# A change to a kernel

A Trainium2 kernel in Tile for eight cores. Each change is traced through the code before it is run; then its result is given, and at the end why.

## The inputs

From the reference program:

~~~python
D_MODEL = 2048
BATCH = 1
SEQ = 256
DEPTH = 1
CHUNK = 64
Q_BLOCK = 128
HEAD_DIM = 128
N_SB_HEADS = 8
N_DIFF_HEADS = 4
SB_WIDTH = N_SB_HEADS * HEAD_DIM
DIFF_WIDTH = N_DIFF_HEADS * 2 * HEAD_DIM
D_MIX = SB_WIDTH + DIFF_WIDTH
IN_COLS = 3 * SB_WIDTH + 3 * DIFF_WIDTH
ROPE_THETA = 10000.0
N_GROUPS = 4
EXPERTS_PER_GROUP = 8
N_EXPERTS = N_GROUPS * EXPERTS_PER_GROUP
D_EXPERT = 512
TOP_K_INNER = 2
NORM_EPS = 1e-6
NEG_INF = -1e30
kernel_name = "hybrid_stickbreak_diffattn_hmoe"
_drawn_inputs = setup_float32
def setup_float32(seed: int = 0) -> dict:
    key = jax.random.key(0)
    ks = jax.random.split(key, 20)
    f32 = jnp.float32
    nrm = lambda k, shape, sc: (jax.random.normal(k, shape, f32) * sc)
    return {
        "x": nrm(ks[0], (BATCH, SEQ, D_MODEL), 1.0),
        "attn_norm_gain": 1.0 + nrm(ks[1], (DEPTH, D_MODEL), 0.02),
        "w_in": nrm(ks[2], (DEPTH, D_MODEL, IN_COLS), D_MODEL ** -0.5),
        "sb_norm_gain": 1.0 + nrm(ks[3], (DEPTH, HEAD_DIM), 0.02),
        "diff_lambda_q1": nrm(ks[4], (DEPTH, HEAD_DIM), 0.1),
        "diff_lambda_k1": nrm(ks[5], (DEPTH, HEAD_DIM), 0.1),
        "diff_lambda_q2": nrm(ks[6], (DEPTH, HEAD_DIM), 0.1),
        "diff_lambda_k2": nrm(ks[7], (DEPTH, HEAD_DIM), 0.1),
        "diff_subln_gain": 1.0 + nrm(ks[8], (DEPTH, 2 * HEAD_DIM), 0.02),
        "w_out": nrm(ks[9], (DEPTH, D_MIX, D_MODEL), D_MIX ** -0.5),
        "ffn_norm_gain": 1.0 + nrm(ks[10], (DEPTH, D_MODEL), 0.02),
        "w_group_router": nrm(ks[11], (DEPTH, D_MODEL, N_GROUPS), D_MODEL ** -0.5),
        "b_group_router": nrm(ks[12], (DEPTH, N_GROUPS), 0.01),
        "w_expert_router": nrm(ks[13], (DEPTH, D_MODEL, N_EXPERTS), D_MODEL ** -0.5),
        "b_expert_router": nrm(ks[14], (DEPTH, N_EXPERTS), 0.01),
        "w_gate": nrm(ks[15], (DEPTH, N_EXPERTS, D_MODEL, D_EXPERT), D_MODEL ** -0.5),
        "w_up": nrm(ks[16], (DEPTH, N_EXPERTS, D_MODEL, D_EXPERT), D_MODEL ** -0.5),
        "w_down": nrm(ks[17], (DEPTH, N_EXPERTS, D_EXPERT, D_MODEL), D_EXPERT ** -0.5),
        "final_norm_gain": 1.0 + nrm(ks[18], (D_MODEL,), 0.02),
    }
def setup_float32(seed=0):
    import zlib
    import numpy as np
    out = dict(_drawn_inputs(seed))
    spreads = {}
    factors = {'diff_lambda_q1': 3.294,
     'diff_subln_gain': 10.604,
     'b_group_router': 14.504,
     'b_expert_router': 22.578,
     'final_norm_gain': 8.046,
     'sb_norm_gain': 6.074,
     'ffn_norm_gain': 4.51}
    for name, (base, spread) in spreads.items():
        noise = np.random.default_rng([zlib.crc32(name.encode()), seed]).standard_normal(out[name].shape)
        drawn = base * np.exp(spread * noise) if base else spread * noise
        out[name] = __import__('jax').numpy.asarray(drawn.astype(out[name].dtype))
    for name, factor in factors.items():
        out[name] = (out[name] * factor).astype(out[name].dtype)
    return out
def setup_inputs():
    return {k: jnp.asarray(v).astype(jnp.bfloat16) for k, v in setup_float32(0).items()}
~~~

## The kernel

This version passes the check below. Parts that the changes do not touch are left out, as marked.

~~~python
import math
import numpy as np
import concourse.bass as bass
from concourse import mybir
# ... lines 5 to 10 stand in the diff
OP = mybir.AluOpType
AX = mybir.AxisListType
ET = mybir.EngineType
K = 1024
EPS = 1e-6
NEG = -1e30
GROUPS = [list(range(8))]
LAM_INIT = 0.8 - 0.6 * math.exp(-0.3 * 0)
NP = 2
def input_shard_spec():
# ... lines 21 to 25 left out
        "w_in": (None, None, "core_a"),
        "w_out": (None, None, c),
        "w_group_router": (None, c, None),
        "w_expert_router": (None, c, None),
    }
def _tables():
    half = 64
    inv = 1.0 / (10000.0 ** (np.arange(half, dtype=np.float32) / half))
    ang = inv[:, None].astype(np.float32) * np.arange(256, dtype=np.float32)[None, :]
# ... lines 35 to 41 stand in the diff
    V, A, G, PE, SP = nc.vector, nc.scalar, nc.gpsimd, nc.tensor, nc.sync
    pid = nc.partition_id()
    with (
        tc.tile_pool(name="sb", bufs=1) as wp,
        tc.tile_pool(name="ps", bufs=1, space=bass.MemoryType.PSUM) as pp,
        tc.tile_pool(name="dr", bufs=1, space=bass.MemoryType.DRAM) as dp,
        tc.manual_schedule(engines={ET.PE}),
    ):
        used = {}
# ... lines 51 to 57 stand in the diff
            cur[0] += n
            assert cur[0] <= 207 * K + 512, (name, cur[0] - 200 * K)
# ... lines 60 to 65 stand in the diff
            return bank("B", shape, dt, 2)
# ... lines 67 to 73 stand in the diff
        gains = D("gains", [128, 2, 16], BF)
        SP.dma_start(out=x_sb[:, 0], in_=ins["x"][0, 0:128, :])
        A.dma_start(out=gains[:, 0], in_=ins["attn_norm_gain"][0].rearrange("(p k) -> p k", p=128))
        SP.dma_start(out=x_sb[:, 1], in_=ins["x"][0, 128:256, :])
        A.preload_act_table_set("natural_log_exp_and_others")
        w_in = ins["w_in"][0].rearrange("(p k) c -> p k c", p=128)
        wqkv = [T(f"w_in{t}", [128, 16, 256], BF, (128 + 8 * t) * K) for t in range(3)]
        def load_qkv(t):
            SP.dma_start(out=wqkv[t][:], in_=w_in[:, :, bass.ds((pid % 4) * 256 + t * 1024, 256)])
# ... lines 83 to 85 left out
        for i, nm in enumerate(("q1", "k1", "q2", "k2")):
            SP.dma_start(out=lamt[:, i], in_=ins["diff_lambda_" + nm][0].partition_broadcast(128))
        cs = T("cs", [128, 2, 256], F32, 98 * K)
        SP.dma_start(out=cs[:], in_=nc.inline_tensor(_tables(), name="rope_tables")[:])
        load_qkv(2)
        hg = D("hg", [128, 3], BF)
        SP.dma_start(out=hg[:, 0:1], in_=ins["sb_norm_gain"][0].rearrange("(p k) -> p k", k=1))
        for t in range(2):
            SP.dma_start(out=hg[:, 1 + t : 2 + t], in_=ins["diff_subln_gain"][0, t * 128 : t * 128 + 128].rearrange("(p k) -> p k", k=1))
# ... lines 95 to 99 left out
        fgain = D("fgain", [128, 4, 128], BF)
# ... lines 101 to 110 left out
        def load_fgain():
            for c4 in range(4):
                SP.dma_start(
                    out=fgain[32 * c4 : 32 * c4 + 32],
                    in_=ins["final_norm_gain"][:].rearrange("(q c i) -> c q i", q=4, c=4)[c4].partition_broadcast(32),
                )
        epst = D("epst", [128, 1], F32)
        V.memset(epst[:], EPS)
        Z = D("Z", [128, 384], BF)
        V.memset(Z[:], 0.0)
        G.affine_select(out=Z[:], in_=Z[:], pattern=[[-1, 384]], compare_op=OP.not_equal, fill=1.0, base=128, channel_multiplier=1)
        idb = Z[:, 128:256]
        idf = D("idf", [128, 128], F32)
        V.memset(idf[:], 0.0)
        G.affine_select(out=idf[:], in_=idf[:], pattern=[[-1, 128]], compare_op=OP.not_equal, fill=1.0, base=0, channel_multiplier=1)
        onesb = D("onesb", [128, 128], BF)
        V.memset(onesb[:], 1.0)
        U = D("U", [128, 128], BF)
        G.affine_select(out=U[:], in_=onesb[:], pattern=[[1, 128]], compare_op=OP.is_gt, fill=0.0, base=0, channel_multiplier=-1)
        negones = T("negones", [128, 128], F32, 102 * K)
        V.memset(negones[:], -1.0)
        Ltri = T("Ltri", [128, 128], F32, 102 * K + 512)
        G.affine_select(out=Ltri[:], in_=negones[:], pattern=[[-1, 128]], compare_op=OP.is_ge, fill=0.0, base=0, channel_multiplier=1)
        bigneg = T("bigneg", [128, 128], BF, 103 * K)
# ... lines 135 to 144 stand in the diff
        B4 = D("B4", [128, 4, 32], F32)
        V.memset(B4[:], 0.0)
        for c4 in range(4):
            G.affine_select(out=B4[:], in_=B4[:], pattern=[[0, 4], [-1, 32]], compare_op=OP.not_equal, fill=1.0, base=-32 * c4, channel_multiplier=1)
        iot = D("iot", [128, NP * 32], F32)
        G.iota(iot[:], pattern=[[1, NP * 32]], base=1, channel_multiplier=0, allow_small_or_imprecise_dtypes=True)
        sel = D("sel", [128, 2, 32], BF)
        for tt in range(2):
            V.tensor_copy(sel[:, tt], Z[:, bass.ds(pid * 32 + (128 - tt * 128), 32)])
        gf = D("gf", [128, 2, 16], F32)
        V.tensor_copy(gf[:, 0], gains[:, 0])
# ... lines 156 to 162 stand in the diff
        bulk = []
        dep = mybir.DependencyInfo(mybir.DependencyClass.Sync, mybir.DependencyReason.DATA)
        def load(tile, src, units=2):
            i = SP.dma_start(out=tile, in_=src)
            if len(bulk) >= 4:
                tc.add_manual_dep(i.ins, bulk[-4].ins.name, dep, reason="pace")
            bulk.extend([i] * units)
        def load_gu(lst, src, nm, base, c):
            w = T(f"{nm}{c}", [128, 4, 2, 512], BF, (base + 8 * c) * K)
            load(w[:].rearrange("p e k f -> p e (k f)"), src[:, :, c * 1024 : c * 1024 + 1024])
# ... lines 173 to 182 stand in the diff
        rstd = T("rstd", [128, 2], F32, 112 * K + 64)
        for tt in range(2):
            A.activation(junk[:], x_sb[:, tt], AF.Square, accum_out=ssq[:, tt : tt + 1])
            for g in range(2):
                pt = pA([128, 8, 128], BF)
                for k in range(8):
                    tr(pt[:, k], x_sb[:, tt, 8 * g + k :: 16], idb)
                V.tensor_tensor(
                    xT[:, 8 * g : 8 * g + 8, tt * 128 : tt * 128 + 128],
                    pt[:],
                    gf[:, 0, 8 * g : 8 * g + 8].unsqueeze(2).to_broadcast([128, 8, 128]),
                    OP.mult,
                )
        A.activation(lnv[:], ssq[:], AF.Ln, scale=1.0 / 2048, bias=epst[:])
        A.activation(rstd[:], lnv[:], AF.Exp, scale=-0.5)
        psq = pA([128, 2, 256])
        psk = pA([128, 2, 256])
        psv = pA([128, 2, 256])
        for ps, w in ((psq, wqkv[0]), (psk, wqkv[1])):
            for ct in range(2):
                for k in range(16):
                    mm(ps[:, ct], w[:, k, ct * 128 : ct * 128 + 128], xT[:, k], start=k == 0, stop=k == 15)
        prb = pB([128, 2, 128])
        for tt in range(2):
            mm(prb[:, tt], rstd[:, tt : tt + 1].to_broadcast([128, 128]), idf[:], start=True, stop=True)
        rbq = T("rbq", [128, 256], F32, 113 * K)
        rbk = T("rbk", [128, 256], F32, 114 * K)
# ... lines 210 to 225 stand in the diff
        V.tensor_reduce(ls[:], lp[:], AX.X, OP.add)
        le = T("le", [128, 2], F32, 107 * K + 32)
        A.activation(le[:], ls[:], AF.Exp)
        nlam = T("nlam", [128, 1], F32, 107 * K + 64)
        V.tensor_tensor(nlam[:], le[:, 1:2], le[:, 0:1], OP.subtract)
        V.tensor_scalar(nlam[:], nlam[:], -LAM_INIT, None, OP.add)
        for c in range(8):
            load_gu(wgs, g_src, "wg", 0, c)
            if c == 1:
                load_small()
        V.tensor_copy(gf[:, 1], gains[:, 1])
        for t in range(2):
            V.tensor_scalar(wrf[:, t], wr[:, t], fgr[:, t : t + 1], None, OP.mult)
        for c in range(4):
            load_gu(wus, u_src, "wu", 64, c)
        cc_cm = tc.collective(
            replica_groups=GROUPS, shared_outs=[ag1[:], x2full[:], lrecv[:]], sems=3
        )
        cc = cc_cm.__enter__()
# ... lines 245 to 257 stand in the diff
                sp = T(f"sp{t}", [128, 384], F32, O + t * 3 * 512 * 2 + 1536)
                A.activation(ab[:], zz[:, 0:384], AF.Abs)
                A.activation(ab[:], ab[:], AF.Exp, scale=-1.0)
                A.activation(ab[:], ab[:], AF.Ln, bias=1.0)
                V.scalar_tensor_tensor(sp[:], zz[:, 0:384], 0.0, ab[:], OP.max, OP.add)
# ... lines 263 to 268 stand in the diff
                mm(zz[:, 0:384], Ltri[:], sp[:], start=False, stop=False, skip_group_check=True)
# ... lines 270 to 276 stand in the diff
                o = pA([128, 256])
                mm(o[:], v[:, 0, t * 128 : t * 128 + 128], aas[t][:, 0:256], start=True, stop=False, skip_group_check=True)
                mm(o[:, 128:256], v[:, 1, t * 128 : t * 128 + 128], aas[t][:, 256:384], start=False, stop=True, skip_group_check=True)
                sq = T(f"sq{t}", [128, 256], BF, O + t * 512)
                A.activation(sq[:], o[:], AF.Square)
                ms = pB([128, 256])
                mm(ms[:], onesb[:], sq[:], start=True, stop=True)
                rs = T(f"rs{t}", [128, 256], F32, O + 2 * K + t * K)
                A.activation(rs[:], ms[:], AF.Ln, scale=1.0 / 128, bias=epst[:])
# ... lines 286 to 313 stand in the diff
                V.tensor_reduce(mx[:], s[:], AX.X, OP.max, negate=True)
                e = T(f"e{qt}", [128, 2, w], F32, o0)
                sm = T(f"sm{qt}", [128, 2], F32, 107 * K + 128 + qt * 128)
                for i in range(2):
                    A.activation(e[:, i], s[:, i], AF.Exp, bias=mx[:, i : i + 1], accum_out=sm[:, i : i + 1])
                rc = T(f"rc{qt}", [128, 2], F32, 107 * K + 160 + qt * 128)
# ... lines 320 to 329 stand in the diff
                o = pA([128, 256])
                mm(o[:], v[:, 0, t * 128 : t * 128 + 128], aT[:, 0:256], start=True, stop=False, skip_group_check=True)
                mm(o[:, 128:256], v[:, 1, t * 128 : t * 128 + 128], aT[:, 256:384], start=False, stop=True, skip_group_check=True)
                sq = T(f"dsq{t}", [128, 256], BF, O + t * 512)
                A.activation(sq[:], o[:], AF.Square)
                os_.append(o)
                sqs.append(sq)
# ... lines 337 to 343 stand in the diff
            for t in range(2):
                V.scalar_tensor_tensor(mixed[:, t], os_[t][:], hg[:, 1 + t : 2 + t], rs[:], OP.mult, OP.mult)
        with tc.If(pid < 4) as cmp:
            stick()
        with cmp.Else():
            diff()
        cc.remote_dma_broadcast_einops(
            ag1[:].rearrange("p r t q -> p r (t q)"),
            mixed[:].rearrange("p t q -> p (t q)"),
            remote_sem=s1, repeat="R p f -> S p R f",
        )
        cc.wait_inc(s1, 16, acquire=[ag1[:]])
        px = pA([128, 2, 256])
        for tt in range(2):
            for k in range(16):
                mm(px[:, tt], ag1[:, k // 2, k % 2, tt * 128 : tt * 128 + 128], wo[:, k], start=k == 0, stop=k == 15)
# ... lines 360 to 363 left out
        for tt in range(2):
            V.tensor_tensor(x2f[:, tt], px[:, tt], xres[:, tt], OP.add)
            A.activation(x2b[:, tt], x2f[:, tt], AF.Copy)
        for tt in range(2):
            cc.remote_dma_broadcast_einops(x2full[:, tt], x2b[:, tt], remote_sem=s2, repeat="R p f -> S p R f")
        px2 = pA([128, 2, 256])
        for tt in range(2):
# ... lines 371 to 375 left out
        pl = pB([128, 2, 36])
        for tt in range(2):
            for c in range(2):
                mm(pl[:, tt], x2T[:, c, tt * 128 : tt * 128 + 128], wrf[:, c], start=c == 0, stop=c == 1)
        V.tensor_copy(lsend[:, :, 0:36], pl[:])
        cc.remote_dma_broadcast_einops(
            lrecv[:], lsend[:].rearrange("p t f -> p (t f)"), remote_sem=s3, repeat="R p f -> S p R f"
        )
        cc.wait_inc(s2, 32, acquire=[x2full[:]])
        cc.wait_inc(s3, 16, acquire=[lrecv[:]])
        cc_cm.__exit__(None, None, None)
        for c in range(4, 8):
            load_gu(wus, u_src, "wu", 64, c)
        load_fgain()
        R0 = 136 * K
        rcur = [R0]
        def R(name, shape, dt=F32):
            n = (int(np.prod(shape[1:])) * mybir.dt.size(dt) + 31) // 32 * 32
            o = rcur[0]
# ... lines 395 to 400 stand in the diff
        rst = R("rst", [128, 2, 1])
        A.activation(rl[:], L[:, :, 36:37], AF.Ln, scale=1.0 / 2048, bias=epst[:])
        A.activation(rst[:], rl[:], AF.Exp, scale=-0.5)
        lg = R("lg", [128, 2, 36])
        for tt in range(2):
            V.scalar_tensor_tensor(lg[:, tt], L[:, tt, 0:36], rst[:, tt], brt[:], OP.mult, OP.add)
        gm = R("gm", [128, 2, 1])
        V.tensor_reduce(gm[:], lg[:, :, 0:4], AX.X, OP.max)
        gd = R("gd", [128, 2, 4])
        V.tensor_tensor(gd[:], lg[:, :, 0:4], gm[:].to_broadcast([128, 2, 4]), OP.subtract)
        ge = R("ge", [128, 2, 4])
        A.activation(ge[:], gd[:], AF.Exp)
        gs = R("gs", [128, 2, 1])
        V.tensor_reduce(gs[:], ge[:], AX.X, OP.add)
        pen = R("pen", [128, 2, 4])
        V.tensor_scalar(pen[:], gd[:], 0.0, NEG, OP.is_lt, OP.mult)
        em = R("em", [128, 2, 4, 8])
        for tt in range(2):
            V.tensor_tensor(em[:, tt], lg[:, tt, 4:36].rearrange("p (g e) -> p g e", g=4), pen[:, tt].unsqueeze(2).to_broadcast([128, 4, 8]), OP.add)
        emf = em[:].rearrange("p t g e -> p t (g e)")
        m1 = R("m1", [128, 2, 1])
        V.tensor_reduce(m1[:], emf, AX.X, OP.max)
        eq1 = R("eq1", [128, 2, 32])
        V.tensor_tensor(eq1[:], emf, m1[:].to_broadcast([128, 2, 32]), OP.is_equal)
        em2 = R("em2", [128, 2, 32])
        V.scalar_tensor_tensor(em2[:], eq1[:], 2 * NEG, emf, OP.mult, OP.add)
        m2 = R("m2", [128, 2, 1])
        V.tensor_reduce(m2[:], em2[:], AX.X, OP.max)
        eq2 = R("eq2", [128, 2, 32])
        V.tensor_tensor(eq2[:], em2[:], m2[:].to_broadcast([128, 2, 32]), OP.is_equal)
        dm = R("dm", [128, 2, 1])
        V.tensor_tensor(dm[:], m2[:], m1[:], OP.subtract)
        ed = R("ed", [128, 2, 1])
# ... lines 434 to 439 stand in the diff
        V.tensor_tensor(M4[:], e1[:], eq2[:, :, bass.ds(pid * 4, 4)], OP.add)
        pc = pB([128, 2, 4])
# ... lines 442 to 500 stand in the diff
                for c4 in range(4):
                    mm(
                        pres[32 * c4 : 32 * c4 + 32, q], sel[:, tt], x2full[:, tt, 2 * q + c4 // 2, (c4 % 2) * 128 : (c4 % 2) * 128 + 128],
                        start=tt == 0, stop=tt == 1, tile_position=(0, 32 * c4),
# ... lines 505 to 611 stand in the diff
~~~

## The check

Each version is built for the chip and then run in the instruction-level simulator with its race detector on. The run must end, and the outputs must be finite and agree with the reference within bounds. A version can fail by a data race, a semaphore race, a deadlock, NaN or inf, wrong values, a read of memory that it has not written, or a refusal by the build. The simulator fills memory that was never written with NaN and refuses most reads of bytes that still belong to an earlier tile. Tile gives a tile its slot at its first write; tiles of one tag take their slots in the order in which the code first writes them, while other ready work may be reordered; a deadlock over slots is found when the kernel is built.

## Change 1, to the kernel above

~~~diff
--- before.py
+++ after.py
@@ -5,6 +5,7 @@
 from concourse.libnrt import PhysicalAddress
 from concourse.replica_groups import get_dma_mask_from_physical, logical_to_physical_core_id
 BF = mybir.dt.bfloat16
+HF = mybir.dt.float16
 F32 = mybir.dt.float32
 I32 = mybir.dt.int32
 AF = mybir.ActivationFunctionType
@@ -35,7 +36,7 @@
     cos, sin = np.cos(ang), np.sin(ang)
     t = np.empty((128, 2, 256), np.float32)
     t[:64, 0], t[64:, 0] = cos, cos
-    t[:64, 1], t[64:, 1] = -sin, sin
+    t[:64, 1], t[64:, 1] = sin, -sin
     return t
 def kernel(tc, ins, outs):
     nc = tc.nc
@@ -51,7 +52,7 @@
         def T(name, shape, dt, off):
             return wp.tile(shape, dt, name=name, offset=off)
         cur = [200 * K]
-        def D(name, shape, dt):
+        def D(name, shape, dt=F32):
             n = int(np.prod(shape[1:])) * mybir.dt.size(dt)
             n = (n + 31) // 32 * 32
             off = cur[0]
@@ -60,6 +61,21 @@
             return wp.tile(shape, dt, name=name, offset=off)
         def bank(tag, shape, dt=F32, bufs=1):
             return pp.tile(shape, dt, name="ps" + tag, tag=tag, bufs=bufs)
+        def view(tile, off, shape, dt=BF):
+            ap = tile[:]
+            names = " ".join(f"x{i}" for i in range(len(ap.shape) - 1))
+            flat = ap.rearrange(f"p {names} -> p ({names})")
+            size = mybir.dt.size(dt)
+            n = int(np.prod(shape[1:])) * size
+            unit = mybir.dt.size(ap.dtype)
+            flat = flat[:, off // unit : (off + n) // unit]
+            if dt != ap.dtype:
+                flat = flat.bitcast(dt)
+            if len(shape) == 2:
+                return flat
+            names = " ".join(f"x{i}" for i in range(len(shape) - 1))
+            sizes = {f"x{i}": v for i, v in enumerate(shape[1:])}
+            return flat.rearrange(f"p ({names}) -> p {names}", **sizes)
         def pA(shape, dt=F32):
             return bank("A", shape, dt, 5)
         def pB(shape, dt=F32):
@@ -67,7 +83,7 @@
         def pC(shape, dt=F32):
             return bank("C", shape, dt, 1)
         mm, tr = PE.matmul, PE.transpose
-        ag1 = T("ag1", [128, 8, 2, 256], BF, 176 * K)
+        ag1 = T("ag1", [128, 8, 2, 256], HF, 176 * K)
         x2full = T("x2full", [128, 2, 8, 256], BF, 184 * K)
         lrecv = T("lrecv", [128, 8, 74], F32, 192 * K)
         x_sb = T("x_sb", [128, 2, 2048], BF, 152 * K)
@@ -135,10 +151,8 @@
         V.memset(bigneg[:], NEG)
         negm = T("negm", [128, 128], BF, 103 * K + 256)
         G.affine_select(out=negm[:], in_=bigneg[:], pattern=[[-1, 128]], compare_op=OP.is_ge, fill=0.0, base=0, channel_multiplier=1)
-        perm = T("perm", [128, 128], BF, 103 * K + 512)
-        V.memset(perm[:], 0.0)
-        for b in (-64, 64):
-            G.affine_select(out=perm[:], in_=perm[:], pattern=[[-1, 128]], compare_op=OP.not_equal, fill=1.0, base=b, channel_multiplier=1)
+        idh = T("idh", [128, 128], HF, 103 * K + 512)
+        G.tensor_copy(idh[:], idb)
         rowind = T("rowind", [1, 128], BF, 103 * K + 768)
         V.memset(rowind[:], 0.0)
         V.memset(rowind[:, 0:64], 1.0)
@@ -156,7 +170,7 @@
         wrf = D("wrf", [128, 2, 36], F32)
         xres = T("xres", [128, 2, 256], F32, 104 * K)
         G.tensor_copy(xres[:], x_sb[:, :, bass.ds(pid * 256, 256)])
-        wgs, wus, wds = [], [], []
+        wgs, wus, wds = [], [], {}
         g_src = ins["w_gate"][0].rearrange("e (p k) f -> p e (k f)", p=128)
         u_src = ins["w_up"][0].rearrange("e (p k) f -> p e (k f)", p=128)
         d_src = ins["w_down"][0].rearrange("e (k p) f -> p e k f", p=128)
@@ -173,10 +187,13 @@
             lst.append(w)
         def load_d(c):
             q, kt = divmod(c, 4)
-            w = T(f"wd{c}", [128, 4, 512], BF, ((144, 152, 160, 168, 176, 128, 136, 184)[c // 2] + 4 * (c % 2)) * K)
-            load(w[:], d_src[:, :, kt, q * 512 : q * 512 + 512], 1)
-            wds.append(w)
-        xT = T("xT", [128, 16, 256], BF, 160 * K)
+            if c < 10:
+                w = T(f"wd{c}", [128, 4, 512], BF, ((144, 152, 160, 168, 136)[c // 2] + 4 * (c % 2)) * K)[:]
+            else:
+                w = view((ws, x2full, ag1)[c // 2 - 5], 4 * K * (c % 2), [128, 4, 512])
+            load(w, d_src[:, :, kt, q * 512 : q * 512 + 512], 1)
+            wds[c] = w
+        xT = T("xT", [128, 16, 256], HF, 160 * K)
         junk = T("junk", [128, 2048], BF, 108 * K)
         ssq = T("ssq", [128, 2], F32, 112 * K)
         lnv = T("lnv", [128, 2], F32, 112 * K + 32)
@@ -210,16 +227,14 @@
         prbf = prb[:].rearrange("p a b -> p (a b)")
         A.activation(rbq[:], prbf, AF.Copy, scale=1.0 / math.sqrt(128.0))
         A.activation(rbk[:], prbf, AF.Copy)
-        for tt in range(2):
+        def project_v(tt):
             for k in range(16):
                 mm(psv[:, tt], xT[:, k, tt * 128 : tt * 128 + 128], wqkv[2][:, k], start=k == 0, stop=k == 15)
-        qk = T("qk", [128, 2, 2, 256], BF, 115 * K)
-        v = T("v", [128, 2, 256], BF, 117 * K)
-        V.tensor_tensor(qk[:, 0], psq[:], rbq[:].unsqueeze(1).to_broadcast([128, 2, 256]), OP.mult)
-        V.tensor_tensor(qk[:, 1], psk[:], rbk[:].unsqueeze(1).to_broadcast([128, 2, 256]), OP.mult)
-        for tt in range(2):
+        qk = T("qk", [128, 2, 2, 256], HF, 115 * K)
+        v = T("v", [128, 2, 256], HF, 117 * K)
+        def evac_v(tt):
             A.activation(v[:, tt], psv[:, tt], AF.Copy, scale=rstd[:, tt : tt + 1])
-        mixed = T("mixed", [128, 2, 256], BF, 118 * K)
+        mixed = T("mixed", [128, 2, 256], HF, 118 * K)
         lp = T("lp", [128, 2, 128], F32, 106 * K)
         V.tensor_tensor(lp[:], lamt[:, 0:4:2], lamt[:, 1:4:2], OP.mult)
         ls = T("ls", [128, 2], F32, 107 * K)
@@ -245,13 +260,17 @@
         s1, s2, s3 = cc.sems
         O = 119 * K
         def stick():
-            po, spms = [], []
-            zzs = []
+            spms, zzs = [], []
+            for t in range(2):
+                for i, (ps, rb) in enumerate(((psq, rbq), (psk, rbk))):
+                    V.tensor_tensor(qk[:, i, t], ps[:, t], rb[:], OP.mult)
+            project_v(0)
             for t in range(2):
                 zz = pA([128, 512])
                 zzs.append(zz)
                 mm(zz[:, 0:256], qk[:, 1, t, 0:128], qk[:, 0, t], start=True, stop=False, skip_group_check=True)
                 mm(zz[:, 256:384], qk[:, 1, t, 128:256], qk[:, 0, t, 128:256], start=False, stop=False, skip_group_check=True)
+            project_v(1)
             for t in range(2):
                 zz = zzs[t]
                 ab = T(f"ab{t}", [128, 384], F32, O + t * 3 * 512 * 2)
@@ -263,6 +282,8 @@
                 dg = sp[:].rearrange("p (a q) -> p a q", a=3)[:, 0:3:2]
                 V.tensor_tensor(dg, dg, U[:].unsqueeze(1).to_broadcast([128, 2, 128]), OP.mult)
                 spms.append(sp)
+            for t in range(2):
+                evac_v(t)
             aas = []
             for t in range(2):
                 zz, sp = zzs[t], spms[t]
@@ -270,7 +291,7 @@
                 mm(zz[:, 128:256], negones[:], sp[:, 256:384], start=False, stop=False, skip_group_check=True)
                 mm(zz[:, 0:128], idb, negm[:], start=False, stop=False, skip_group_check=True)
                 mm(zz[:, 256:384], idb, negm[:], start=False, stop=True, skip_group_check=True)
-                aa = T(f"aa{t}", [128, 384], BF, O + 6 * K + t * 768)
+                aa = T(f"aa{t}", [128, 384], HF, O + 6 * K + t * 768)
                 A.activation(aa[:], zz[:, 0:384], AF.Exp)
                 aas.append(aa)
             for t in range(2):
@@ -286,28 +307,33 @@
                 A.activation(rs[:], rs[:], AF.Exp, scale=-0.5)
                 V.scalar_tensor_tensor(mixed[:, t], o[:], hg[:, 0:1], rs[:], OP.mult, OP.mult)
         def diff():
-            qkf = qk[:].rearrange("p a h q -> p (a h) q")
-            rot = T("rot", [128, 4, 256], BF, O)
-            t1 = T("t1", [128, 4, 256], F32, O + 2 * K)
-            for i in range(2):
-                pm = pA([128, 2, 256])
-                mm(pm[:].rearrange("p h q -> p (h q)"), perm[:], qk[:, i].rearrange("p h q -> p (h q)"), start=True, stop=True)
-                V.tensor_tensor(t1[:, 2 * i : 2 * i + 2], pm[:], cs[:, 1].unsqueeze(1).to_broadcast([128, 2, 256]), OP.mult)
-                t2 = T(f"t2{i}", [128, 2, 256], F32, 108 * K + i * 2 * K)
-                G.tensor_tensor(t2[:], qk[:, i], cs[:, 0].unsqueeze(1).to_broadcast([128, 2, 256]), OP.mult)
-                V.tensor_tensor(rot[:, 2 * i : 2 * i + 2], t1[:, 2 * i : 2 * i + 2], t2[:], OP.add)
+            rot = T("rot", [128, 2, 2, 256], HF, O)
+            prods = []
+            for i, rb in enumerate((rbq, rbk)):
+                t = T(f"csr{i}", [128, 2, 256], F32, 108 * K + i * 2 * K)
+                G.tensor_tensor(t[:], cs[:], rb[:].unsqueeze(1).to_broadcast([128, 2, 256]), OP.mult)
+                prods.append(t)
+            for i, ps in enumerate((psq, psk)):
+                for c in range(2):
+                    t1 = T(f"t1{i}{c}", [128, 256], F32, O + (2 + 2 * c) * K)
+                    t2 = T(f"t2{i}{c}", [128, 256], F32, O + (3 + 2 * c) * K)
+                    V.tensor_tensor(t1[:], ps[:, c], prods[i][:, 0], OP.mult)
+                    V.tensor_tensor(t2[0:64], ps[64:128, c], prods[i][64:128, 1], OP.mult)
+                    V.tensor_tensor(t2[64:128], ps[0:64, c], prods[i][0:64, 1], OP.mult)
+                    G.tensor_tensor(rot[:, i, c], t1[:], t2[:], OP.add)
+            project_v(0)
             mrow = rowind[:]
             s0 = pA([128, 2, 128])
             s1_ = pA([128, 2, 256])
             for i in range(2):
-                mm(s0[:, i], rot[:, i, 0:128], rot[:, 2 + i, 0:128], start=i == 0, stop=False, skip_group_check=True)
+                mm(s0[:, i], rot[:, 0, i, 0:128], rot[:, 1, i, 0:128], start=i == 0, stop=False, skip_group_check=True)
                 mm(s0[:, i, 64:128], mrow, bigneg[0:1, 0:64], start=False, stop=True, skip_group_check=True)
             for i in range(2):
-                mm(s1_[:, i], rot[:, i, 128:256], rot[:, 2 + i], start=i == 0, stop=False, skip_group_check=True)
+                mm(s1_[:, i], rot[:, 0, i, 128:256], rot[:, 1, i], start=i == 0, stop=False, skip_group_check=True)
                 mm(s1_[:, i, 192:256], mrow, bigneg[0:1, 0:64], start=False, stop=True, skip_group_check=True)
-            pT = pB([128, 3, 128], BF)
-            aT = T("aT", [128, 384], BF, 112 * K + 128)
-            blk = 0
+            project_v(1)
+            pT = pB([128, 3, 128], HF)
+            aT = T("aT", [128, 384], HF, 112 * K + 128)
             for qt, s, w in ((0, s0, 128), (1, s1_, 256)):
                 o0 = O + 2 * K + qt * 3 * K
                 mx = T(f"mx{qt}", [128, 2], F32, 107 * K + 96 + qt * 128)
@@ -320,10 +346,12 @@
                 V.reciprocal(rc[:], sm[:])
                 V.tensor_tensor(rc[:, 1:2], rc[:, 1:2], nlam[:], OP.mult)
                 V.tensor_scalar(e[:, 1], e[:, 1], rc[:, 1:2], None, OP.mult)
-                ab = T(f"dab{qt}", [128, w], BF, o0 + 2 * K)
+                ab = T(f"dab{qt}", [128, w], HF, o0 + 2 * K)
                 V.scalar_tensor_tensor(ab[:], e[:, 0], rc[:, 0:1], e[:, 1], OP.mult, OP.add)
                 for kt in range(w // 128):
-                    tr(pT[:, kt if qt == 0 else kt + 1], ab[:, kt * 128 : kt * 128 + 128], idb)
+                    tr(pT[:, kt if qt == 0 else kt + 1], ab[:, kt * 128 : kt * 128 + 128], idh[:])
+            for t in range(2):
+                evac_v(t)
             V.tensor_copy(aT[:], pT[:].rearrange("p a q -> p (a q)"))
             os_, sqs = [], []
             for t in range(2):
@@ -337,7 +365,7 @@
             ms = pB([128, 256])
             for t in range(2):
                 mm(ms[:], onesb[:], sqs[t][:], start=t == 0, stop=t == 1)
-            rs = T("drs", [128, 256], F32, 113 * K)
+            rs = T("drs", [128, 256], F32, O + 8 * K)
             A.activation(rs[:], ms[:], AF.Ln, scale=1.0 / 256, bias=epst[:])
             A.activation(rs[:], rs[:], AF.Exp, scale=-0.5)
             V.tensor_scalar(rs[:], rs[:], 1.0 - LAM_INIT, None, OP.mult)
@@ -395,6 +423,7 @@
             rcur[0] += n
             assert rcur[0] <= 144 * K
             return wp.tile(shape, dt, name=name, offset=o)
+        ws = T("ws", [128, 4096], BF, 128 * K)
         L = R("L", [128, 2, 37])
         V.tensor_reduce(L[:].rearrange("p t f -> p (t f)"), lrecv[:].rearrange("p r f -> p f r"), AX.X, OP.add)
         rl = R("rl", [128, 2, 1])
@@ -434,6 +463,8 @@
         last_exp = A.activation(ed[:], dm[:], AF.Exp)
         tab = A.preload_act_table_set("silu_and_others")
         tc.add_manual_dep(tab.ins, last_exp.ins.name, dep, reason="table")
+        M32 = R("M32", [128, 2, 32], BF)
+        V.tensor_tensor(M32[:], eq1[:], eq2[:], OP.add)
         e1 = R("e1", [128, 2, 4])
         V.tensor_copy(e1[:], eq1[:, :, bass.ds(pid * 4, 4)])
         M4 = R("M4", [128, 2, 4], BF)
@@ -442,59 +473,74 @@
         mm(pc[:, 0], U[:], M4[:, 0], start=True, stop=True)
         mm(pc[:, 1], U[:], M4[:, 1], start=True, stop=False)
         mm(pc[:, 1], onesb[:], M4[:, 0], start=False, stop=True)
-        pm_ = R("pm_", [128, 2, 4])
+        pm_ = D("pm_", [128, 2, 4])
         V.scalar_tensor_tensor(pm_[:], pc[:], 1.0, M4[:], OP.add, OP.mult)
-        P = R("P", [128, 2, NP, 4, 32], BF)
+        P = view(ws, 0, [128, 2, NP, 4, 32])
+        PW = view(ws, K, [128, 2, NP, 4, 32])
+        hT = T("hT", [128, 16, NP * 128], BF, 192 * K)
+        rslot = D("rslot", [128, NP, 1], F32)
         iv = iot[:].rearrange("p (a s) -> p a s", a=NP).unsqueeze(2).to_broadcast([128, NP, 4, 32])
         def over_slots(t):
             return t.unsqueeze(1).to_broadcast([128, NP, 4]).unsqueeze(3).to_broadcast([128, NP, 4, 32])
-        for tt in range(2):
-            V.tensor_tensor(P[:, tt], iv, over_slots(pm_[:, tt]), OP.is_equal)
-        hT = T("hT", [128, 16, NP * 128], BF, 192 * K)
-        for k in range(16):
-            pg = pA([128, NP * 128])
+        def slots(t, a):
+            return t[:, a].rearrange("p j s -> p (j s)")
+        def one_hot(pos):
             for tt in range(2):
-                mm(
-                    pg[:],
-                    x2full[:, tt].rearrange("p r q -> p (r q)")[:, k::16],
-                    P[:, tt].rearrange("p a j s -> p (a j s)"),
-                    start=tt == 0, stop=tt == 1,
-                )
-            if k % 2 == 0:
-                V.tensor_scalar(hT[:, k], pg[:], gf[:, 1, k : k + 1], None, OP.mult)
-            else:
-                A.activation(hT[:, k], pg[:], AF.Copy, scale=gf[:, 1, k : k + 1])
+                V.tensor_tensor(P[:, tt], iv, over_slots(pos[:, tt]), OP.is_equal)
+        def gather():
+            for k in range(16):
+                pg = pA([128, NP * 128])
+                for tt in range(2):
+                    mm(
+                        pg[:],
+                        x2full[:, tt].rearrange("p r q -> p (r q)")[:, k::16],
+                        P[:, tt].rearrange("p a j s -> p (a j s)"),
+                        start=tt == 0, stop=tt == 1,
+                    )
+                if k % 2 == 0:
+                    V.tensor_scalar(hT[:, k], pg[:], gf[:, 1, k : k + 1], None, OP.mult)
+                else:
+                    A.activation(hT[:, k], pg[:], AF.Copy, scale=gf[:, 1, k : k + 1])
+        def slot_rstd():
+            prs = pB([128, NP, 2])
+            for a in range(NP):
+                for tt in range(2):
+                    mm(prs[:, a], slots(P[:, tt], a), rhl[:, tt], start=tt == 0, stop=tt == 1)
+            V.tensor_reduce(rslot[:], prs[:], AX.X, OP.add)
+        def weighted(Cw):
+            for tt in range(2):
+                G.tensor_tensor(PW[:, tt], P[:, tt], over_slots(w4[:, tt]), OP.mult)
+            pcw = pB([128, NP, 2, 128], BF)
+            for a in range(NP):
+                for tt in range(2):
+                    tr(pcw[:, a, tt], slots(PW[:, tt], a), idb)
+            V.tensor_copy(Cw, pcw[:].rearrange("p a t q -> p a (t q)"))
+        one_hot(pm_)
+        gather()
+        pcnt = pB([128, 32])
+        for tt in range(2):
+            mm(pcnt[:], onesb[:], M32[:, tt], start=tt == 0, stop=tt == 1)
+        cmax = R("cmax", [128, 1])
+        V.tensor_reduce(cmax[:], pcnt[:], AX.X, OP.max)
+        cmaxi = R("cmaxi", [128, 1], I32)
+        V.tensor_copy(cmaxi[:], cmax[:])
         wA = R("wA", [128, 2, 1])
         V.tensor_scalar(wA[:], ed[:], 1.0, None, OP.add)
         V.tensor_tensor(wA[:], wA[:], gs[:], OP.mult)
         V.reciprocal(wA[:], wA[:])
         wB = R("wB", [128, 2, 1])
         V.tensor_tensor(wB[:], wA[:], ed[:], OP.mult)
-        w4 = R("w4", [128, 2, 4])
+        w4 = D("w4", [128, 2, 4])
         w4b = R("w4b", [128, 2, 4])
         V.tensor_tensor(w4[:], e1[:], wA[:].to_broadcast([128, 2, 4]), OP.mult)
         V.tensor_tensor(w4b[:], eq2[:, :, bass.ds(pid * 4, 4)], wB[:].to_broadcast([128, 2, 4]), OP.mult)
         V.tensor_tensor(w4[:], w4[:], w4b[:], OP.add)
-        PW = R("PW", [128, 2, NP, 4, 32], BF)
-        for tt in range(2):
-            G.tensor_tensor(PW[:, tt], P[:, tt], over_slots(w4[:, tt]), OP.mult)
-        rhl = R("rhl", [128, 2, 2], BF)
+        rhl = D("rhl", [128, 2, 2], BF)
         V.tensor_copy(rhl[:, :, 0:1], rst[:])
         V.tensor_tensor(rhl[:, :, 1:2], rst[:], rhl[:, :, 0:1], OP.subtract)
-        def slots(t, a):
-            return t[:, a].rearrange("p j s -> p (j s)")
-        prs = pB([128, NP, 2])
-        for a in range(NP):
-            for tt in range(2):
-                mm(prs[:, a], slots(P[:, tt], a), rhl[:, tt], start=tt == 0, stop=tt == 1)
-        rslot = D("rslot", [128, NP, 1], F32)
-        V.tensor_reduce(rslot[:], prs[:], AX.X, OP.add)
-        pcw = pB([128, NP, 2, 128], BF)
-        for a in range(NP):
-            for tt in range(2):
-                tr(pcw[:, a, tt], slots(PW[:, tt], a), idb)
-        Cw = D("Cw", [128, NP, 256], BF)
-        V.tensor_copy(Cw[:], pcw[:].rearrange("p a t q -> p a (t q)"))
+        slot_rstd()
+        Cw0 = D("Cw", [128, NP, 256], BF)
+        weighted(Cw0[:])
         pres = pC([128, 4, 128])
         for q in range(4):
             for tt in range(2):
@@ -505,107 +551,158 @@
                     )
         res = D("res", [128, 4, 128], BF)
         V.tensor_copy(res[:], pres[:])
-        for c in range(16):
+        for c in range(10):
             load_d(c)
-        gu = [[pA([128, 512]) for _ in range(NP)] for _ in range(2)]
-        for i, ws in enumerate((wgs, wus)):
+        most = nc.values_load(cmaxi[0:1, 0:1], min_val=0, max_val=256)
+        def gate_up():
+            gu = [[pA([128, 512]) for _ in range(NP)] for _ in range(2)]
+            for i, ws in enumerate((wgs, wus)):
+                for a in range(NP):
+                    for k in range(16):
+                        for j in range(4):
+                            mm(
+                                gu[i][a][32 * j : 32 * j + 32, :],
+                                hT[:, k, a * 128 + j * 32 : a * 128 + j * 32 + 32],
+                                ws[k // 2][:, j, k % 2],
+                                start=k == 0, stop=k == 15, tile_position=(0, 32 * j),
+                            )
+            return gu
+        def hidden(gu, hidT, u):
             for a in range(NP):
-                for k in range(16):
-                    for j in range(4):
-                        mm(
-                            gu[i][a][32 * j : 32 * j + 32, :],
-                            hT[:, k, a * 128 + j * 32 : a * 128 + j * 32 + 32],
-                            ws[k // 2][:, j, k % 2],
-                            start=k == 0, stop=k == 15, tile_position=(0, 32 * j),
-                        )
-        hidT = T("hidT", [128, 4, NP, 128], BF, 0)
-        for a in range(NP):
-            sl = T(f"sl{a}", [128, 512], F32, (2 + 2 * a) * K)
-            hid = T(f"hid{a}", [128, 512], BF, (6 + a) * K)
-            last_silu = A.activation(sl[:], gu[0][a][:], AF.Silu, scale=rslot[:, a])
-            V.scalar_tensor_tensor(hid[:], gu[1][a][:], rslot[:, a], sl[:], OP.mult, OP.mult)
-            ph = pB([128, 4, 128], BF)
-            for kt in range(4):
-                tr(ph[:, kt], hid[:, kt * 128 : kt * 128 + 128], idb)
-            V.tensor_copy(hidT[:, :, a], ph[:])
-        recv = [T(f"recv{q}", [128, 8, 128], BF, (24 + 2 * q) * K) for q in range(4)]
-        send = [T(f"send{q}", [128, 8, 128], BF, (16 + 2 * q) * K) for q in range(4)]
-        fin = T("fin", [128, 4, 128], F32, 40 * K)
-        fing = T("fing", [128, 4, 128], F32, 44 * K)
-        fss = T("fss", [128, 4], F32, 42 * K)
+                sl = view(ag1, 3 * a * K, [128, 512], F32)
+                hid = view(ag1, (2 + 3 * a) * K, [128, 512])
+                last = A.activation(sl, gu[0][a][:], AF.Silu, scale=rslot[:, a])
+                V.scalar_tensor_tensor(hid, gu[1][a][:], rslot[:, a], sl, OP.mult, OP.mult)
+                ph = pB([128, 4, 128], BF)
+                for kt in range(4):
+                    tr(ph[:, kt], hid[:, kt * 128 : kt * 128 + 128], idb)
+                V.tensor_copy(hidT[:, :, a], ph[:])
+            return last
+        fo = view(wgs[6], 0, [128, 512])
         gout = dp.tile([256, 2048], BF, name="gout")
-        cc_cm = tc.collective(replica_groups=GROUPS, shared_outs=[r[:] for r in recv] + [gout[:]], sems=5)
+        hidT0 = view(ag1, 6 * K, [128, 4, NP, 128])
+        last = hidden(gate_up(), hidT0, "")
+        def finish_experts(npair):
+            u = f"_{npair}"
+            ntot = npair * NP
+            hidT = [hidT0]
+            if npair == 1:
+                Cw = Cw0
+            else:
+                posp = D("posp" + u, [128, 2, 4], F32)
+                for p in range(1, npair):
+                    hidT.append(view(ws, 2 * p * K, [128, 4, NP, 128]))
+                    V.memset(hidT[p], 0.0)
+                    with tc.If(most > 32 * NP * p):
+                        V.tensor_scalar(posp[:], pm_[:], float(-32 * NP * p), None, OP.add)
+                        one_hot(posp)
+                        gather()
+                        slot_rstd()
+                        hidden(gate_up(), hidT[p], f"{p}" + u)
+                Cw = view(wus[0], 0, [128, ntot, 256])
+                for p in range(npair):
+                    V.tensor_scalar(posp[:], pm_[:], float(-32 * NP * p), None, OP.add)
+                    one_hot(posp)
+                    weighted(Cw[:, NP * p : NP * p + NP, :])
+            for p in range(npair):
+                moved = view(wgs[0], 2 * p * K, [128, 4, NP, 128])
+                V.tensor_copy(moved, hidT[p])
+                hidT[p] = moved
+            recv = [view(wgs[3], 2 * K * q, [128, 8, 128]) for q in range(4)]
+            send = [view(wgs[2], 2 * K * q, [128, 8, 128]) for q in range(4)]
+            fin = view(wgs[5], 0, [128, 4, 128], F32)
+            fing = view(wgs[5], 2 * K, [128, 4, 128], F32)
+            fss = view(wgs[5], 4 * K, [128, 4], F32)
+            cc_cm = tc.collective(replica_groups=GROUPS, shared_outs=recv, sems=4)
+            cc = cc_cm.__enter__()
+            sems = cc.sems
+            bulk[:] = before
+            for c in range(10, 16):
+                load_d(c)
+            if npair == 1:
+                tab = A.preload_act_table_set("natural_log_exp_and_others")
+                tc.add_manual_dep(tab.ins, last.ins.name, dep, reason="table")
+            pt_ = pC([128, 1])
+            def reduce_quarter(q):
+                cc.wait_inc(sems[q], 16, acquire=[recv[q]])
+                pf = pA([128, 128])
+                for r in range(8):
+                    mm(pf[:], idb, recv[q][:, r], start=r == 0, stop=r == 7)
+                V.tensor_tensor(fin[:, q], pf[:], res[:, q], OP.add)
+                fj = view(wgs[5], 5 * K + q * 256, [128, 128])
+                A.activation(fj, fin[:, q], AF.Square, accum_out=fss[:, q : q + 1])
+                (V if q == 3 else G).tensor_tensor(fing[:, q], fin[:, q], fgain[:, q], OP.mult)
+            def sum_squares(q):
+                mm(pt_[:], B4[:].rearrange("p c t -> p (c t)"), fss[:, q : q + 1], start=q == 0, stop=q == 3)
+            for q in range(4):
+                y = view(wgs[1], 2 * K * q, [128, NP, 512]) if npair == 1 else view(wus[1 + q], 0, [128, ntot, 512])
+                def down(p):
+                    ys = [pA([128, 512]) for _ in range(NP)]
+                    for kt in range(4):
+                        for a in range(NP):
+                            for j in range(4):
+                                mm(
+                                    ys[a][32 * j : 32 * j + 32, :],
+                                    hidT[p][:, kt, a, 32 * j : 32 * j + 32],
+                                    wds[q * 4 + kt][:, j],
+                                    start=kt == 0, stop=kt == 3, tile_position=(0, 32 * j),
+                                )
+                    V.tensor_copy(y[:, NP * p], ys[0][:])
+                    A.activation(y[:, NP * p + 1], ys[1][:], AF.Copy)
+                if npair > 1:
+                    V.memset(y[:, NP:, :], 0.0)
+                down(0)
+                for p in range(1, npair):
+                    with tc.If(most > 32 * NP * p):
+                        down(p)
+                for sg in range(2):
+                    pc_ = pB([128, 4, 128])
+                    for s in range(4):
+                        S = sg * 4 + s
+                        for a in range(ntot):
+                            for c4 in range(4):
+                                mm(
+                                    pc_[32 * c4 : 32 * c4 + 32, s],
+                                    Cw[:, a, S * 32 : S * 32 + 32],
+                                    y[:, a, c4 * 128 : c4 * 128 + 128],
+                                    start=a == 0, stop=a == ntot - 1, tile_position=(0, 32 * c4),
+                                )
+                    if sg == 0:
+                        V.tensor_copy(send[q][:, 0:4], pc_[:])
+                    else:
+                        A.activation(send[q][:, 4:8], pc_[:], AF.Copy)
+                cc.remote_dma_broadcast_einops(recv[q], send[q], remote_sem=sems[q], rearrange="R p S f -> S p R f")
+                if q >= 2:
+                    reduce_quarter(q - 2)
+            reduce_quarter(2)
+            for q in range(3):
+                sum_squares(q)
+            reduce_quarter(3)
+            sum_squares(3)
+            fl = view(wgs[5], 6 * K, [128, 1], F32)
+            A.activation(fl, pt_[:], AF.Ln, scale=1.0 / 2048, bias=epst[:])
+            fr = view(wgs[5], 6 * K + 32, [128, 1], F32)
+            A.activation(fr, fl, AF.Exp, scale=-0.5)
+            V.tensor_scalar(fo, fing.rearrange("p q c -> p (q c)"), fr, None, OP.mult)
+            cc_cm.__exit__(None, None, None)
+        before = list(bulk)
+        with tc.If(most > 32 * NP, preferred_fallthrough_block=False) as many:
+            finish_experts(4)
+        with many.Else():
+            finish_experts(1)
+        cc_cm = tc.collective(replica_groups=GROUPS, shared_outs=[gout[:]], sems=1)
         cc = cc_cm.__enter__()
-        sems = cc.sems
-        tab = A.preload_act_table_set("natural_log_exp_and_others")
-        tc.add_manual_dep(tab.ins, last_silu.ins.name, dep, reason="table")
-        pt_ = pC([128, 1])
-        def reduce_quarter(q):
-            cc.wait_inc(sems[q], 16, acquire=[recv[q][:]])
-            pf = pA([128, 128])
-            for r in range(8):
-                mm(pf[:], idb, recv[q][:, r], start=r == 0, stop=r == 7)
-            V.tensor_tensor(fin[:, q], pf[:], res[:, q], OP.add)
-            fj = T(f"fj{q}", [128, 128], BF, 43 * K + q * 256)
-            A.activation(fj[:], fin[:, q], AF.Square, accum_out=fss[:, q : q + 1])
-            (V if q == 3 else G).tensor_tensor(fing[:, q], fin[:, q], fgain[:, q], OP.mult)
-        def sum_squares(q):
-            mm(pt_[:], B4[:].rearrange("p c t -> p (c t)"), fss[:, q : q + 1], start=q == 0, stop=q == 3)
-        for q in range(4):
-            ys = [pA([128, 512]) for _ in range(NP)]
-            for kt in range(4):
-                for a in range(NP):
-                    for j in range(4):
-                        mm(
-                            ys[a][32 * j : 32 * j + 32, :],
-                            hidT[:, kt, a, 32 * j : 32 * j + 32],
-                            wds[q * 4 + kt][:, j],
-                            start=kt == 0, stop=kt == 3, tile_position=(0, 32 * j),
-                        )
-            y = T(f"y{q}", [128, NP, 512], BF, (8 + 2 * q) * K)
-            V.tensor_copy(y[:, 0], ys[0][:])
-            A.activation(y[:, 1], ys[1][:], AF.Copy)
-            for sg in range(2):
-                pc_ = pB([128, 4, 128])
-                for s in range(4):
-                    S = sg * 4 + s
-                    for a in range(NP):
-                        for c4 in range(4):
-                            mm(
-                                pc_[32 * c4 : 32 * c4 + 32, s],
-                                Cw[:, a, S * 32 : S * 32 + 32],
-                                y[:, a, c4 * 128 : c4 * 128 + 128],
-                                start=a == 0, stop=a == NP - 1, tile_position=(0, 32 * c4),
-                            )
-                if sg == 0:
-                    V.tensor_copy(send[q][:, 0:4], pc_[:])
-                else:
-                    A.activation(send[q][:, 4:8], pc_[:], AF.Copy)
-            cc.remote_dma_broadcast_einops(recv[q][:], send[q][:], remote_sem=sems[q], rearrange="R p S f -> S p R f")
-            if q >= 2:
-                reduce_quarter(q - 2)
-        reduce_quarter(2)
-        for q in range(3):
-            sum_squares(q)
-        reduce_quarter(3)
-        sum_squares(3)
-        fl = T("fl", [128, 1], F32, 42 * K + 64)
-        A.activation(fl[:], pt_[:], AF.Ln, scale=1.0 / 2048, bias=epst[:])
-        fr = T("fr", [128, 1], F32, 42 * K + 96)
-        A.activation(fr[:], fl[:], AF.Exp, scale=-0.5)
-        fo = T("fo", [128, 512], BF, 48 * K)
-        V.tensor_scalar(fo[:], fing[:].rearrange("p q c -> p (q c)"), fr[:], None, OP.mult)
         rows = gout[:].rearrange("(r t) (q c i) -> r c t q i", r=8, q=4, c=4)
         for arm in tc.SwitchCoreId([ET.Pool], n=512):
             r = arm.logical % 8
             dst = logical_to_physical_core_id(arm.logical - r, arm.node_id_4, trn_type="TRN2")
             pa = PhysicalAddress.from_phys(dst)
             cc.remote_dma(
-                rows[r].rearrange("c t q i -> c t q i"), fo[:], remote_sem=sems[4], pid=pa.pnc, routing_id=pa.rid,
+                rows[r].rearrange("c t q i -> c t q i"), fo, remote_sem=cc.sems[0], pid=pa.pnc, routing_id=pa.rid,
                 dma_engine_mask=get_dma_mask_from_physical(arm.pa.phys, dst),
             )
         with tc.If(pid == 0):
-            cc.wait_inc(sems[4], 96, acquire=[gout[:]])
+            cc.wait_inc(cc.sems[0], 96, acquire=[gout[:]])
             for h in range(2):
                 (SP, A)[h].dma_start(out=outs[0][0, 128 * h : 128 * h + 128], in_=gout[128 * h : 128 * h + 128])
         cc_cm.__exit__(None, None, None)
~~~

### Trace

1. Hunks in order:
 - `HF` is added.
 - The sin signs in `_tables` swap.
 - `D` gains a default dtype, and `view` is new.
 - `ag1`, `xT`, `qk`, `v`, `mixed`, `rot`, `aa`, `aT`, `dab` and `pT` become fp16.
 - `perm` becomes `idh`.
 - `load_d` takes chunks 10-15 from `ws`, `x2full` and `ag1`.
 - The V projection moves into both branches, and rope is done by partition-shifted Vector operations.
 - `drs` moves to O + 8K.
 - `ws` is added at 128K, and `M32`, `cmax`, `cmaxi` and `most` are added.
 - The expert tail becomes a two-way If, with one four-semaphore collective per arm.
 - The `gout` exchange becomes its own collective.

2. Rope sign. Wanted: rows 0-63 get x·cos − x[64+]·sin. `t2[0:64] = ps[64:128, c] * prods[i][64:128, 1]`, and the table now stores −sin in rows 64-127. Rows 64-127 get `ps[0:64]` times +sin. Correct, and the removed `perm` matmul is replaced. Each such operation has one PSUM and one SBUF input, both starting at the same partition, and the output starts at 0 or 64. The one-PSUM-input rule holds. `csr` folds in `rbq`/`rbk`, so the rstd and 1/sqrt(128) factors survive.

3. fp16 operands. Matmuls now pair fp16 with bf16 (`w` with `xT`, `ag1` with `wo`), with no fp32 in the pair. The Trainium skill does not say that such a pair is barred. The transpose `tr(pT…, ab…, idh[:])` has fp16 input, identity and output, as a dtype-preserving transpose needs. Remote copy `mixed` to `ag1` is fp16 on both sides. The values are normalised outputs times gains near 10, far under 65504. `G.tensor_copy(idh[:], idb)` reads SBUF, and 256 bytes at 103.5K end where `rowind` starts.

4. Tag A slots, five. `psq`, `psk` and `psv` are now live inside both arms. Does stick run out? `zz0` and `zz1` make five. `o` needs a sixth, but both `zz` end at the `aa` exponentials, before `o` is first written. In diff, `s0` and `s1_` make five, and the two `o` follow their last reads by Exp. Even if `psq` is held until the other arm's reads, five suffice. Tag B: `prb` is read before the If, and diff then holds `pT` and `ms`, two.

5. SBUF in diff, with O = 119K. `rot` 0-2K; t1/t2 2-6K; `e0` 2-3K, `dab0` 4-4.25K; `e1` 5-7K, `dab1` 7-7.5K; `drs` 8-9K, ending at 128K. `csr` takes 108-112K, where `junk` is finished. `aT` ends at 112K+896, below `rbq` at 113K. The i=1 t1/t2 tiles reuse i=0's bytes only after the GpSimd add that reads them. No clash.

6. V path. `project_v(0)`, `project_v(1)`, then `evac_v` for both, then `o` matmuls: in both arms every half of `v` is written before it is read. The halves of `psv` are sequential groups, the second starting after the first stopped, so clearing the bank's bits harms nothing.

7. `view` arithmetic. `ag1` is 8K. `sl` lies at 0-2K and 3-5K, `hid` at 2-3K and 5-6K, `hidT0` (4·2·128·2 = 2K) at 6-8K. Disjoint. `ws` holds `P` at 0-1K, `PW` at 1-2K, `hidT[1..3]` at 2-8K. `recv` and `send` fill 8K each of `wgs[3]` and `wgs[2]`; `fin`, `fing`, `fss`, `fj`, `fl` sit at 0-2, 2-4, 4, 5-6 and 6K of `wgs[5]`. All stay inside 8K tiles.

8. Late `wd` chunks. Chunks 14 and 15 fill `ag1`, which overwrites `hidT0`. `V.tensor_copy(moved, hidT[p])` stands before `load_d(10…)` and the reads use `moved`, so Tile's write-after-read edge covers it. Chunks 12 and 13 overwrite `x2full` after `pres` and every `gather`.

9. Chunks 8 and 9 land at 136-144K, on the R tiles. `rst`, `gs`, `e1` and `eq2` end before `load_d`; `pm_`, `w4` and `rhl` moved to D. But `cmaxi` is an R tile: does `values_load(cmaxi…)` after the loop deadlock with wd8? R fills only a little over 2K by then, so `cmaxi` does lie under wd8. wd8 can get those bytes only when `cmaxi` is released, which needs the values_load. That load depends only on `cmaxi`'s copy, not on wd8. Only PE is under `manual_schedule`; the Sync queue may place the ready load ahead of the blocked DMA. PE issues no DMA here. So an order exists; this is the riskiest spot.

10. D growth: `pm_`, `w4`, `rhl` and `posp`, 32 bytes each, 128 in all. Printed D tiles sum to about 6.3K of 7.5K; the rest is in left-out lines, so the total cannot be formed. Growth is small.

11. Branch agreement. `pcnt` sums `M32` over all 256 tokens for each of the 32 experts, from `lrecv`, which every core reduces in the same order. So `most` agrees on all cores, and all enter the same collective. The old kernel passed with 64 slots per expert, so the Else arm should be taken, unless an overflow had been tolerated, in which case the new arm computes it. That arm: positions shift by −64p, `hidT[p]` and `y[:, NP:]` are zeroed before conditional writes, `Cw` is rebuilt per p. No unwritten read.

12. Collective in the Else arm. Four semaphores, one per quarter, each waited once at 16. `recv` views `wgs[3]`, whose last reads are the gate matmuls. They are earlier accesses of the same tile and `shared_outs=recv` names it. `bulk[:] = before` restores pacing, so the second arm does not depend on DMAs in the other. `gout` keeps its count of 96 on its own semaphore, and `fo` is written in both arms.

13. Tables and PSUM. `last` is the final Silu, and the Ln set is preloaded behind it. `pres` is read by `res` before `pt_` takes tag C. The tail uses two `ys` plus `pf` in tag A.

14. No fault is established. The riskiest new access is wd8 over `cmaxi`; the line `tc.manual_schedule(engines={ET.PE})` leaves Sync free to reorder, which closes it. A build-time slot deadlock is the main alternative. A pass is forecast.

Verdict before the run: it passes the check (chance of passing: 71 in 100).

### Result

The version passed the check.

## Why change 1 passed

A near version deadlocked:

~~~text
concourse.bass_interp.DeadlockException: Deadlock detected!
Tile fo_880 (needed by I-3964, InstTensorScalarPtr from kernel.py::686) is waiting for a slot of tag 'offset=49152 bytes=1024 bufs=1 align_bytes=32' of pool 'sb' (bufs=1); live tiles on the bytes of that tag's free slots: wg6_349.
If tiles on the same bytes must be live at the same time, give one of them other bytes, for example with offset= or a larger ring window.
Core 0 deadlocked waiting for tile slot fo_880 (space=SB, bytes=131072, tag=Some("offset=49152 bytes=1024 bufs=1 align_bytes=32_sb_102")) in instruction I-3964
~~~

From that version to this one:

~~~diff
--- before.py
+++ after.py
@@ -579,5 +579,5 @@
                 V.tensor_copy(hidT[:, :, a], ph[:])
             return last
-        fo = T("fo", [128, 512], BF, 48 * K)
+        fo = view(wgs[6], 0, [128, 512])
         gout = dp.tile([256, 2048], BF, name="gout")
         hidT0 = view(ag1, 6 * K, [128, 4, NP, 128])
@@ -684,5 +684,5 @@
             fr = view(wgs[5], 6 * K + 32, [128, 1], F32)
             A.activation(fr, fl, AF.Exp, scale=-0.5)
-            V.tensor_scalar(fo[:], fing.rearrange("p q c -> p (q c)"), fr, None, OP.mult)
+            V.tensor_scalar(fo, fing.rearrange("p q c -> p (q c)"), fr, None, OP.mult)
             cc_cm.__exit__(None, None, None)
         before = list(bulk)
@@ -699,5 +699,5 @@
             pa = PhysicalAddress.from_phys(dst)
             cc.remote_dma(
-                rows[r].rearrange("c t q i -> c t q i"), fo[:], remote_sem=cc.sems[0], pid=pa.pnc, routing_id=pa.rid,
+                rows[r].rearrange("c t q i -> c t q i"), fo, remote_sem=cc.sems[0], pid=pa.pnc, routing_id=pa.rid,
                 dma_engine_mask=get_dma_mask_from_physical(arm.pa.phys, dst),
             )
~~~

The place most easily broken is the reuse of bytes that the expert weights still hold. Inside the two arms, `recv`, `send`, `fin`, `fing`, `fss`, `y` and `moved` all go into `wgs`/`wus` tiles. These weights are still read in the first arm by `gate_up()` under `with tc.If(most > 32 * NP * p):`.

The kernel keeps this right by making each scratch buffer a `view` of the live tile instead of a new tile: `fo = view(wgs[6], 0, [128, 512])`. A view of the live tile needs no slot of its own. Its write is one more access to `wg6`, which Tile orders behind the matmul reads of `wgs`.

The near version had `fo = T("fo", [128, 512], BF, 48 * K)`. That is byte 49152, the start of `wg6` (base 0 + 8·6 K). Its message says that `fo_880`, needed by I-3964, an InstTensorScalarPtr, waits for a slot whose bytes the live tile `wg6_349` holds. The message gives line 686, which by the numbers of the second hunk is `V.tensor_scalar(fo[:], …)`; it is likely the first-traced one, in the `finish_experts(4)` arm. The second arm, `finish_experts(1)`, traced later, writes `fo` as well. Why `wg6_349` was still live there is not named; likely its release does not come before that write in the conditional code. The deciding rule, from the message, is that a separate tile on a live tile's bytes waits for its slot.

On a chip. No chip run of this version is shown, and a pass in the simulator leaves that open.

The trace in hindsight. The forecast was right. Step 7 came nearest: it checks `recv`, `send` and `fin` as offsets inside 8K weight tiles. It never says that a view of the live tile needs no slot of its own, and it leaves out `fo`, the buffer on which the near version failed. Step 12 says only that `fo` "is written in both arms".

Step 14 misplaces the risk in "The riskiest new access is wd8 over `cmaxi`": the near version shows the risk at `fo` over `wg6`.

Step 9's overlap does hold. The R tiles before `cmaxi`, all printed, add up to 2,208 bytes, so it lies under wd8 (136K to 140K). Its reordering argument about the Sync queue is a guess, though the pass settles that no deadlock arises. Step 10's space sum rested on left-out lines; the build settles it.

To carry over. When a change adds scratch inside `If` arms on bytes of tiles that an arm still reads, check for each buffer whether it is a new tile, which waits for a slot, or a view of the live tile, which needs only ordering.
